# A change to a kernel

A Trainium2 kernel in raw Bass. Each change is traced through the code before it is run; then its result is given, and at the end why.

## The inputs

From the reference program:

~~~python
D_MODEL = 1024
BATCH = 1
SEQ = 256
DEPTH = 2
N_A_LAYERS = DEPTH // 2
N_B_LAYERS = DEPTH - N_A_LAYERS
RMS_EPS = 1e-6
RET_HEADS = D_MODEL // 256
RET_QK_DIM = D_MODEL // RET_HEADS
RET_V_DIM = 2 * D_MODEL // RET_HEADS
RET_IN_WIDTH = 6 * D_MODEL
RET_CHUNK = 128
RET_ROT_BASE = 10000.0
GN_EPS = 1e-6
ATT_HEADS = 16
ATT_HEAD_DIM = D_MODEL // ATT_HEADS
DIL_GROUPS = ((128, 1), (512, 4), (2048, 16))
N_GROUPS = 3
ATT_BLOCK = 128
ROPE_THETA = 500000.0
ROPE_DIMS = ATT_HEAD_DIM // 4
Q_WIDTH = N_GROUPS * ATT_HEADS * ATT_HEAD_DIM
D_FF = 2816
CONV_WIDTH = 3
MEM_LEN = 256
EPS = 1e-6
GLA_HEADS = 4
GLA_DV = 96
GLA_DK = 48
GLA_QK = GLA_HEADS * GLA_DK
GLA_WIDTH = GLA_HEADS * GLA_DV
GLA_GATE_RANK = 16
GLA_TAU = 16.0
GLA_CHUNK = 64
CONV_WIDTH_2 = 256
CONV_K = 3
MLA_HEADS = 6
MLA_NOPE = 64
MLA_ROPE = 32
MLA_V = 64
MLA_Q_RANK = 256
MLA_KV_RANK = 256
MLA_WIDTH = MLA_HEADS * MLA_V
ROPE_BASE = 10000.0
Q_BLOCK = 128
D_MIX = GLA_WIDTH + CONV_WIDTH_2 + MLA_WIDTH
def setup_inputs(seed=0):
    out = dict(first_inputs(seed))
    for name, value in second_inputs(seed + 1).items():
        if name != "x":
            out[name + "_2"] = value
    return out
def setup_inputs(seed=0):
    import zlib
    import numpy as np
    out = dict(_drawn_inputs(seed))
    spreads = {}
    factors = {'kv_norm': 3.264,
     'norm_ffn_post': 2.89,
     'ffn_conv_b': 2.833,
     'norm_mix_2': 4.492,
     'gla_b_gate_2': 44.078,
     'gla_norm_2': 64.0,
     'mla_q_norm_2': 8.0,
     'mla_kv_norm_2': 8.0,
     'norm_xattn_2': 29.041,
     'norm_mem_2': 27.652,
     'norm_final_2': 7.945}
    for name, (base, spread) in spreads.items():
        noise = np.random.default_rng([zlib.crc32(name.encode()), seed]).standard_normal(out[name].shape)
        drawn = base * np.exp(spread * noise) if base else spread * noise
        out[name] = __import__('jax').numpy.asarray(drawn.astype(out[name].dtype))
    for name, factor in factors.items():
        out[name] = (out[name] * factor).astype(out[name].dtype)
    return out
~~~

## The kernel

This version passes the check below. Parts that the changes do not touch are left out, as marked.

~~~python
from contextlib import ExitStack
import numpy as np
import concourse.bass as bass
from concourse import mybir
ALU = mybir.AluOpType
ACT = mybir.ActivationFunctionType
F32 = mybir.dt.float32
F32R = mybir.dt.float32r
I32 = mybir.dt.int32
AX_X = mybir.AxisListType.X
P = 128
SEQ = 256
NT = SEQ // P
D = 1024
KD = D // P
# ... lines 16 to 18 left out
ATT_HEADS, ATT_HD, GROUPS = 16, 64, ((128, 1), (512, 4), (2048, 16))
NG = len(GROUPS)
ROPE_DIMS = ATT_HD // 4
PAIRS = ATT_HEADS // 2
PLACES = ((0, 0), (0, 1), (1, 1), (0, 2), (1, 2), (1, 0))
CLASSES = 2 * NT
CLS = SEQ // CLASSES
assert all(d == 1 or d % CLASSES == 0 for w, d in GROUPS)
DIL_W = SEQ + 2 * CLS
V_PLACES = tuple((h, g) for g in range(NG) for h in range(2))
PW = 2 * NG * ATT_HD
ITEMS = 2 * NG
D_FF = 2816
# ... lines 32 to 35 left out
GLA_H, GLA_DK, GLA_DV, GLA_C, GLA_RANK, GLA_TAU = 4, 48, 96, 64, 16, 16.0
GQK, GV = GLA_H * GLA_DK, GLA_H * GLA_DV
NCHUNK = SEQ // GLA_C
GLA_HALF, GLA_PAIRS = P // 2, GLA_H // 2
CONV = 256
MLA_H, NOPE, MROPE, MV = 6, 64, 32, 64
# ... lines 42 to 44 left out
RANK = 256
# ... lines 46 to 52 left out
CW = 2048
RAW = 3
RING = 3
# ... lines 56 to 58 left out
def weight_blocks():
    r = np.arange
    blocks = []
# ... lines 62 to 66 left out
    def ffn(layer):
        for i in range(FF_TILES):
            cols = np.concatenate([r(P) + i * P + half * D_FF for half in range(2)])
            blocks.append(("block", "ffn_w_up", layer, cols, r(KD)))
            if i % 2 and i > 1:
                blocks.append(("out", "ffn_w_down", layer, r(D), r(2) + i - 3))
        blocks.append(("out", "ffn_w_down", layer, r(D), r(2) + 2 * (UPS - 1)))
    ffn(0)
# ... lines 75 to 84 stand in the diff
    pairs = lambda p, q: np.concatenate([r(P) + CUT[s] + u * P for u in range(2) for s in (p, q)])
    mem = r(MEM_H * MEM_HD)
    for l in range(DEPTH):
        blocks.append(("block", "mem_wk_2", l, mem, r(KD)))
        for cols in (part(9, 10), part(0, 1, 3), part(2)):
# ... lines 90 to 92 left out
        for cols in (part(11, 12), part(4), pairs(5, 7), pairs(6, 8)):
# ... lines 94 to 101 left out
    chunks, starts, at = [], [], 0
    for kind, name, layer, cols, ks in weight_blocks():
        step = 2 if kind == "out" else KD if len(cols) * KD == CW else 4
# ... lines 105 to 118 left out
def shape_tables():
# ... lines 120 to 122 left out
    ident = np.eye(P, dtype=f)
# ... lines 124 to 127 left out
    ang = (n.astype(f)[None, :] * inv[:, None]).astype(f).astype(np.float64)
    cos, sin = np.cos(ang).astype(f), np.sin(ang).astype(f)
    ret = np.concatenate(decay + [cos, sin], axis=1)
    classes = [[n[2 * t + c::CLASSES] for c in range(2)] for t in range(NT)]
    place = np.concatenate([keys for halves in classes for keys in halves])
    def mask(g, queries, keys):
        window, dil = GROUPS[g]
        dist = queries[:, None] - keys[None, :]
        return np.where((dist >= 0) & (dist % dil == 0) & (dist <= window), f(0), f(NEG)).astype(f)
    masks = []
    for qt in range(NT):
        masks.append(mask(0, place[qt * P:(qt + 1) * P], place))
        masks.append(np.concatenate([np.concatenate([mask(g, own, own) for g in ((1, 2), (2, 1))[c]], axis=1)
# ... lines 141 to 150 stand in the diff
    after = (same & (tok[:, None] > tok[None, :])).astype(f)
    inv = (f(1.0) / (f(10000.0) ** (np.arange(0, MROPE, 2, dtype=f) / f(MROPE)))).astype(f)
    sec = np.concatenate(causal + [upto, after, np.broadcast_to(inv, (P, MROPE // 2))], axis=1)
    return ident, np.ascontiguousarray(ret), np.ascontiguousarray(dil), np.ascontiguousarray(sec)
def hybrid_stack(nc, x_in, x_cols_in, wstream, cols_d, rows_in, gate_in, mem_in, mem_cols_in, pos_in, ident_d, ret_in, dil_in, sec_in, out):
    chunks, starts, _ = chunk_plan()
# ... lines 157 to 159 left out
    with ctx:
        def sb(name, shape, dt=F32):
            return ctx.enter_context(nc.sbuf_tensor(name, shape, dt))
        def sem(name):
            return ctx.enter_context(nc.semaphore(name))
        raw = sb("raw", [P, RAW, CW])
        whi = sb("whi", [P, RING, CW], F32R)
        wlo = sb("wlo", [P, RING, CW], F32R)
        x = sb("x", [P, NT, D])
# ... lines 169 to 176 stand in the diff
        tables = sb("tables", [P, 2048])
        wgate = sb("wgate", [GLA_RANK + 1, DEPTH * GQK])
# ... lines 179 to 182 left out
        rstd_row = sb("rstd_row", [P, SEQ])
        arena = sb("arena", [P, 13344])
        sq_sum, rstd, var_eps, half = stat[:, 0:8], stat[:, 8:16], stat[:, 16:24], stat[:, 24:32]
# ... lines 186 to 192 left out
        ones = stat[:, 70:71]
        x_sq, x_rstd, ph_rstd = stat[:, 78:80], stat[:, 80:82], stat[:, 82:84]
# ... lines 195 to 199 left out
        pair = ctx.enter_context(nc.psum_tensor("pair", [P, 2, 2, 512], F32))
        bank = ctx.enter_context(nc.psum_tensor("bank", [P, 4, 512], F32))
        acc = bank[:, :, :].rearrange("p (t n) c -> p t (n c)", t=NT)
        def cut(at, *shape):
            n = int(np.prod(shape))
            v = arena[:, at:at + n]
            if len(shape) == 2:
                v = v.rearrange("p (a b) -> p a b", a=shape[0])
            elif len(shape) == 3:
                v = v.rearrange("p (a b c) -> p a b c", a=shape[0], b=shape[1])
            return v
# ... lines 211 to 224 left out
        f_gelu = [cut(512 + i * SEQ, SEQ) for i in range(2)]
        f_gv = [cut(1024 + i * SEQ, SEQ) for i in range(2)]
# ... lines 227 to 244 stand in the diff
        c_b, c_g = c_bg[:, :, 0:SEQ], c_bg[:, :, SEQ:2 * SEQ]
        c_c, c_u, c_o = (cut(7776 + i * 512, 2, SEQ) for i in range(3))
# ... lines 247 to 264 left out
        upto, after = tables[:, 384:512], tables[:, 512:640]
        inv_freq = tables[:, 640:656]
        rstd_sq = tables[:, 700:956]
        ang, turns, tmp16 = (tables[:, 700 + i * 32:732 + i * 32].rearrange("p (t f) -> p t f", t=NT) for i in range(3))
# ... lines 269 to 288 left out
        tables_in = sem("tables_in")
# ... lines 290 to 293 left out
        hi_ready, lo_ready, chunk_used = sem("hi_ready"), sem("lo_ready"), sem("chunk_used")
        half_used = sem("half_used")
        drained_a = [sem(f"drained_by_act{i}") for i in range(2)]
        drained_v = [sem(f"drained_by_dve{i}") for i in range(2)]
# ... lines 298 to 304 stand in the diff
        x_ready, post_ready = sem("x_ready"), sem("post_ready")
        dve_step, act_step = sem("dve_step"), sem("act_step")
# ... lines 307 to 309 left out
        cross_out, conv_done, gelu_done = sem("cross_out"), sem("conv_done"), sem("gelu_done")
# ... lines 311 to 313 left out
        roped, qk_turned, qk_out = sem("roped"), sem("qk_turned"), sem("qk_out")
        max_ready, exp_done, p_turned = sem("max_ready"), sem("exp_done"), sem("p_turned")
        pt_act, pt_dve = sem("pt_by_act"), sem("pt_by_dve")
# ... lines 317 to 319 left out
        p_weighed, pair_mixed = sem("p_weighed"), sem("pair_mixed")
# ... lines 321 to 326 left out
        q_hi, q_lo = sem("q_hi"), sem("q_lo")
        o_split = sem("o_split")
# ... lines 329 to 336 left out
            def up(self, what, k=1):
                self.n[what] = self.n.get(what, 0) + k
                return self.n[what]
            def at(self, what):
                return self.n.get(what, 0)
            def next_block(self, reader):
                p = self.block % 2
                before = dict(self.by[p])
                self.block += 1
                self.by[p][reader] += 1
                return p, self.by[p][reader], before
# ... lines 348 to 354 left out
        LAST = ATT_HEADS - 1
        def dil_banks(n):
            b = 2 if n == LAST else 0
            return bank[:, b:b + 2, :].rearrange("p a b -> p (a b)")
        def in_place(rows):
            return rows.rearrange("p (r j) -> p r j", r=CLASSES)
        def by_class(rows):
            return rows.rearrange("p (j r) -> p r j", r=CLASSES)
# ... lines 363 to 370 left out
        block = ctx.enter_context(nc.Block())
# ... lines 372 to 416 left out
        def _(pool):
# ... lines 418 to 462 left out
            def group_rsqrt():
                pool.wait_ge(var_ready, w.up("var"))
                pool.tensor_tensor(var_eps[:, 0:NT], sq_sum[:, 0:NT], ffn_eps, ALU.add).then_inc(rstd_step, 1)
# ... lines 466 to 470 left out
            post_rsqrt()
            pool.wait_ge(x_ready, w.up("x", NT))
# ... lines 473 to 479 stand in the diff
            load_gain(2)
            x_rsqrt()
# ... lines 482 to 486 left out
            pool.dma_start(tables[:, 0:656], sec_in).then_inc(tables_in, 16)
# ... lines 488 to 533 left out
        def _(pe):
# ... lines 535 to 539 left out
            def begin_block(reader):
                p, _, before = w.next_block(reader)
                if before["a"]:
                    pe.wait_ge(drained_a[p], before["a"])
                if before["v"]:
                    pe.wait_ge(drained_v[p], before["v"])
# ... lines 546 to 573 stand in the diff
                wd = len(cs)
                first, last = (0, wd) if part is None else (part * wd // 2, (part + 1) * wd // 2)
                left = (KD if len(ks) == 4 else len(ks))
                k = 0
                between = list(between)
# ... lines 579 to 598 left out
            def features(reader, hi, lo, k0=0, lhs_ready=None, between=()):
                p = begin_block(reader)
                between = list(between)
                for k in range(0, KD, 4):
# ... lines 603 to 606 left out
                    for s in range(4):
# ... lines 608 to 624 left out
                        for f in range(4):
                            sl = slice(s * 512 + f * P, s * 512 + (f + 1) * P)
# ... lines 627 to 630 left out
                        if s == 3:
                            mm.then_inc(chunk_used, 1)
# ... lines 633 to 639 stand in the diff
                pe.wait_ge(lo_ready, c + 1)
                slot = c % RING
                if held is not None:
                    order = [("low", k) for k in range(3)] + [i for k in range(KD - 3) for i in (("high", k), ("low", k + 3))] + [("high", k) for k in range(KD - 3, KD)]
                    for step, k in order:
                        (high_row if step == "low" else low_row)(k)
# ... lines 646 to 654 stand in the diff
                    mm.then_inc(chunk_used, 1)
                    w.chunk += 1
                    return
                if merged:
# ... lines 659 to 668 stand in the diff
                        else:
                            mm = product(pair[:, p, f, 0:SEQ], whi[:, slot, sl], wlo[:, slot, sl], ahi[:, k, :], alo[:, k, :], k == 0, k == KD - 1)
                    if k == KD - 1:
                        mm.then_inc(chunk_used, 1)
# ... lines 673 to 675 left out
            def to_model(hi, lo, tiles, first, last, into=None, between=(), tile_ready=None, second_free=None):
                between = list(between)
# ... lines 678 to 789 left out
            def spread_rows():
                pe.wait_ge(x_rstd_ready, w.up("x_rstd", NT))
                for t in range(NT):
                    mm = pe.matmul(bank[:, 0, t * P:(t + 1) * P], x_rstd[:, t:t + 1].to_broadcast([P, P]), ident[:, :], start=True, stop=True)
# ... lines 794 to 801 stand in the diff
                        for part in range(NT):
                            rows = slice(c * CLS + part * CLS // NT, c * CLS + (part + 1) * CLS // NT)
                            mm = pe.matmul(bank[rows, 0, t:t + 1], of_class[:, :, 2 * t + c], x_rstd[:, part:part + 1], start=True, stop=True,
                                           tile_position=(0, rows.start))
                mm.then_inc(rstd_spread, 1)
# ... lines 807 to 862 left out
            def ffn(l):
# ... lines 864 to 866 left out
                for j in range(UPS + 1):
# ... lines 868 to 872 left out
                    if j:
                        i = j - 1
                        to_model(bhi, blo, (2 * (i % 4), 2 * (i % 4) + 1), i == 0, i == UPS - 1,
# ... lines 876 to 903 stand in the diff
                            g = 0 if part == 0 else ((1, 2), (2, 1))[c][part - 1]
                            i = PLACES.index((h, g))
                            rows = slice((i % 2) * ATT_HD, (i % 2 + 1) * ATT_HD)
# ... lines 907 to 915 stand in the diff
                n = 2 * b + h
                pe.wait_ge(p_weighed, 2 * (n + 1))
                for qt in range(NT):
                    for s in range(0, DIL_W, P):
                        mm = pe.transpose(dil_banks(n)[:, qt * 512 + s:qt * 512 + s + P], d_p[n % 2][:, qt * DIL_W + s:qt * DIL_W + s + P], ident[:, :])
                mm.then_inc(p_turned, 1)
            def dil_mix(b):
                pe.wait_ge(pt_act, 2 * (b + 1))
                pe.wait_ge(pt_dve, 2 * (b + 1))
                pe.wait_ge(drained_a[d_vpair[b][0]], d_vpair[b][1])
                if b and b < PAIRS - 1:
                    pe.wait_ge(o_split, b)
                v = d_v[b % 2]
                out_t = [mixed_bank(b)[h * ATT_HD:(h + 1) * ATT_HD, :] for h in range(2)]
                pt = [d_pt[h].rearrange("p (q c) -> p q c", q=NT) for h in range(2)]
                for kt in range(NT):
                    for h in range(2):
                        pe.matmul(out_t[h].rearrange("p (q c) -> p q c", q=NT), v[:, kt, h * ATT_HD:(h + 1) * ATT_HD],
                                  pt[h][:, :, kt * P:(kt + 1) * P], start=kt == 0, stop=False, skip_group_check=True)
                for qt in range(NT):
                    for c in range(2):
                        for h in range(2):
                            item = slice(P + c * P + h * ATT_HD, P + c * P + (h + 1) * ATT_HD)
                            own = slice(qt * P + c * CLS, qt * P + (c + 1) * CLS)
                            mm = pe.matmul(out_t[h][:, own], v[:, qt, item], pt[h][:, qt, SEQ + c * CLS:SEQ + (c + 1) * CLS], start=False,
                                           stop=(qt, c) == (NT - 1, 1), skip_group_check=True)
                mm.then_inc(pair_mixed, 1)
            aside = next_pair()
            keep_warm(aside, 18)
            pe.wait_ge(post_ready, 2 + 4)
            held = []
# ... lines 947 to 980 stand in the diff
                         second_free=None if i else second_free)
            def dil_out(i, t, nb, ending=None):
                slot = (w.chunk + i // 2) % RING
                sl = slice(i % 2 * D + nb * 512, i % 2 * D + (nb + 1) * 512)
# ... lines 985 to 1015 left out
            for l in range(DEPTH):
# ... lines 1017 to 1101 left out
                    if t == NT - 1:
                        mm.then_inc(gla_pe, 1)
# ... lines 1104 to 1110 stand in the diff
                    mm.then_inc(qk_turned, 1)
                def mla_scores(h):
# ... lines 1113 to 1116 left out
                    pe.wait_ge(qk_out, 3 * PAIRS + l * MLA_H + h + 1)
# ... lines 1118 to 1264 left out
        def _(act):
# ... lines 1266 to 1285 left out
            def used(k):
                for _ in range(k):
                    split_hi(w.chunk)
                    w.chunk += 1
                act.wait_ge(chunk_used, w.chunk)
            def passed():
                w.chunk += 1
                act.wait_ge(chunk_used, w.chunk)
            def catch_up():
                split_hi(w.chunk - 1)
# ... lines 1296 to 1330 left out
            def read_block(dst, cs=None, func=ACT.Copy, scale=None):
                p, n, _ = w.next_block("a")
                wd = 512 if cs is None else cs
                if scale is None:
                    ins = act.activation(dst, pair[:, p, :, 0:wd], func)
                else:
                    for t in range(NT):
                        ins = act.activation(dst[:, t, :], pair[:, p, t, 0:wd], func, scale=scale[:, t:t + 1])
                ins.then_inc(drained_a[p], 1)
# ... lines 1340 to 1451 left out
            for k in range(KD):
                if k % 2 == 0:
                    act.wait_ge(turned_lo, w.at("turn") - KD // 2 + k // 2 + 1)
                ins = act.activation(in_place(ahi[:, k, :]), by_class(bank[:, k // 2, (k % 2) * SEQ:(k % 2 + 1) * SEQ]), ACT.Copy,
                               scale=cols[:, COLS["norm_mix_pre"] + KD + k:COLS["norm_mix_pre"] + KD + k + 1])
# ... lines 1457 to 1466 stand in the diff
                shift, total = (last_nmx, last_den) if n == LAST else (nmx, den)
                for qt, sl in enumerate((slice(0, DIL_W), slice(DIL_W, 2 * DIL_W))):
                    act.activation(d_p[n % 2][:, sl], d_p[n % 2][:, sl], ACT.Exp, bias=shift[:, qt:qt + 1],
                                   scale=ATT_HD ** -0.5, accum_out=total[:, qt:qt + 1]).then_inc(exp_done, 1)
            def dil_pt(b, h):
                n = 2 * b + h
                act.wait_ge(p_turned, n + 1)
                act.activation(d_pt[n % 2][:, 0:DIL_W], dil_banks(n)[:, 0:DIL_W], ACT.Copy).then_inc(pt_act, 1)
            def read_values(v):
                p, n, _ = w.next_block("a")
                low, high = slice(0, CLS), slice(CLS, P)
                for t in range(NT):
                    act.activation(v[low, t, 0:2 * P], pair[low, p, t, 0:2 * P], ACT.Copy, scale=ph_rstd[low, t:t + 1]).then_inc(act_step, 1)
                    act.activation(v[high, t, :].rearrange("p (a d) -> p a d", a=3)[:, 0:3:2, :],
                                   pair[high, p, t, 0:2 * P].rearrange("p (a d) -> p a d", a=2), ACT.Copy,
                                   scale=ph_rstd[high, t:t + 1]).then_inc(act_step, 1)
# ... lines 1483 to 1524 stand in the diff
            w.chunk += 1
            dil_pt(c, 1)
# ... lines 1527 to 1535 left out
            for l in range(DEPTH):
# ... lines 1537 to 1616 left out
                ins.then_inc(drained_a[p], 1)
# ... lines 1618 to 1620 left out
                def mla(g):
                    if 0 <= g - 3 < MLA_H:
                        h = g - 3
# ... lines 1624 to 1630 stand in the diff
                        act.wait_ge(max_ready, mla_at(l) + h + 1)
                        for qt, sl in enumerate((slice(0, P), slice(P, 384))):
                            act.activation(m_p[h % 2][:, sl], m_p[h % 2][:, sl], ACT.Exp, bias=nmx[:, qt:qt + 1],
                                           scale=MQK ** -0.5, accum_out=den[:, qt:qt + 1]).then_inc(exp_done, 1)
                    if g >= 5 and g % 2:
                        a = (g - 5) // 2
                        act.wait_ge(mixed, RET_HEADS + l * (MLA_H + MEM_H) + 2 * (a + 1))
# ... lines 1638 to 1753 left out
        def _(dve):
# ... lines 1755 to 1763 left out
            def used(k):
                for _ in range(k):
                    split_lo(w.chunk)
                    w.chunk += 1
                dve.wait_ge(chunk_used, w.chunk)
            def passed():
                w.chunk += 1
                dve.wait_ge(chunk_used, w.chunk)
            def catch_up():
                split_lo(w.chunk - 1)
            def step(ins):
                ins.then_inc(dve_step, 1)
                dve.wait_ge(dve_step, w.up("step"))
# ... lines 1777 to 1969 left out
            def ffn(l):
# ... lines 1971 to 1976 left out
                for i in range(FF_TILES):
# ... lines 1978 to 2007 left out
                    if l and i == 2 * MEM_AT + 1:
# ... lines 2009 to 2011 left out
                        dve.wait_ge(drained_v[p], n)
                        dve.tensor_copy(warm_v, half[:, 0:1]).then_inc(mem_row_ready, 1)
# ... lines 2014 to 2016 left out
                        gv_low(i)
                    if i % 2 and i > 1:
                        used(1)
                add_post()
            ffn(0)
            w.up("spread")
            rows_out([(bhi, blo, 0)], [COLS["kv_norm"]], True, True)
            catch_up()
            for k in range(KD):
# ... lines 2026 to 2040 stand in the diff
                dve.wait_ge(scored, RET_HEADS + n + 1)
                if n and own is None:
# ... lines 2043 to 2053 left out
            def dil_max(b, h):
                n = 2 * b + h
                in_blocks = lambda rows: rows.rearrange("p (q a c) -> p q a c", q=NT, c=P)
                softmax_max(by_rows(dil_banks(n)), in_blocks(d_mask), in_blocks(d_p[n % 2]), ((False, 0, 0, 0), (False, 1, 1, 1)),
                            ATT_HD ** -0.5, n, n - 1 if n >= 2 else 0, (last_mx, last_nmx) if n == LAST else None)
            def dil_pt(b, h):
                n = 2 * b + h
                dve.wait_ge(p_turned, n + 1)
                if n >= 2:
                    dve.wait_ge(pair_mixed, b)
                dve.tensor_copy(d_pt[n % 2][:, DIL_W:2 * DIL_W], dil_banks(n)[:, 512:512 + DIL_W]).then_inc(pt_dve, 1)
            def dil_weigh(b, h):
                n = 2 * b + h
                dve.wait_ge(exp_done, 2 * (n + 1))
                if n:
                    dve.wait_ge(p_weighed, 2 * n)
                step(dve.reciprocal(rden, last_den if n == LAST else den))
                for t in range(NT):
                    sl = slice(t * DIL_W, (t + 1) * DIL_W)
                    dve.tensor_scalar(d_p[n % 2][:, sl], d_p[n % 2][:, sl], rden[:, t:t + 1], None, ALU.mult).then_inc(p_weighed, 1)
            dve.wait_ge(tables_in, 16)
            def dil_osplit(b):
                dve.wait_ge(pair_mixed, b + 1)
                src = in_place(mixed_bank(b))
                dve.tensor_copy(by_class(bhi[:, KD + b, :]), src).then_inc(dve_step, 1)
                dve.wait_ge(dve_step, w.up("step"))
# ... lines 2080 to 2120 stand in the diff
            dil_pt(c, 1)
            split_lo(w.chunk - 2)
            dil_osplit(c)
# ... lines 2124 to 2376 left out
            dve.scalar_tensor_tensor(xn[:, 0, first], x[:, 0, first], x_rstd[:, 0:1], gain_row[:, first], ALU.mult, ALU.mult).then_inc(dve_step, 1)
            dve.wait_ge(x_ssq, NT * (4 + 2 * DEPTH) + 3)
            dve.tensor_scalar(var_eps[:, 0:1], sq_sum[:, 0:1], sq_sum[:, 1:2], EPS, ALU.add, ALU.add).then_inc(rstd_step, 1)
            dve.scalar_tensor_tensor(xn[:, 0, second], x[:, 0, second], x_rstd[:, 0:1], gain_row[:, second], ALU.mult, ALU.mult).then_inc(x_ready, 1)
            dve.wait_ge(x_rstd_ready, NT * (4 + 2 * DEPTH) + 2)
            dve.scalar_tensor_tensor(xn[:, 1, second], x[:, 1, second], x_rstd[:, 1:2], gain_row[:, second], ALU.mult, ALU.mult).then_inc(x_ready, 1)
def kernel(**inputs):
# ... lines 2384 to 2389 stand in the diff
        m = a[name] if layer is None else a[name][layer]
        m = m.reshape(-1, P, m.shape[1])[ks][:, :, cs].transpose(1, 0, 2)
# ... lines 2392 to 2397 left out
    cols = np.concatenate([tile(a["norm_mix_pre"]), tile(a["kv_norm"]), tile(a["norm_ffn_pre"]), tile(a["ret_gn_gain"]),
                           tile(a["norm_mix_2"]), tile(a["norm_xattn_2"]), tile(a["norm_mem_2"]), tile(gla),
                           tile(a["mla_q_norm_2"]), tile(a["mla_kv_norm_2"]), ff, cw], axis=1)
    post, ffp = a["norm_mix_post"], a["norm_ffn_post"]
    rows = np.stack([post[0], ffp[0], post[1], ffp[1], a["norm_final_2"]])
    gate = np.concatenate([a["gla_w_gate_2"], a["gla_b_gate_2"][:, None, :]], axis=1).transpose(1, 0, 2).reshape(GLA_RANK + 1, -1)
    ident, ret, dil, sec = shape_tables()
# ... lines 2405 to 2411 left out
    args = [nc.dram_tensor(k, v.shape, mybir.dt.from_np(v.dtype), kind="ExternalInput").ap() for k, v in arrays.items()]
    args.append(nc.dram_tensor("out_d", (SEQ, D), F32, kind="ExternalOutput").ap())
# ... lines 2414 to 2416 left out
~~~

## The check

Each version is built for the chip and then run in the instruction-level simulator with its race detector on. The run must end, and the outputs must be finite and agree with the reference within bounds. A version can fail by a data race, a semaphore race, a deadlock, NaN or inf, wrong values, a read of memory that it has not written, or a refusal by the build. The simulator fills memory that was never written with NaN and refuses most reads of bytes that still belong to an earlier tile.

## Change 1, to the kernel above

~~~diff
--- before.py
+++ after.py
@@ -75,10 +75,10 @@
     gw = ATT_HEADS * ATT_HD
     for b in range(PAIRS):
         at = lambda places: np.concatenate([r(ATT_HD) + g * gw + (2 * b + h) * ATT_HD for h, g in places])
-        cols = at(PLACES)
-        blocks.append(("block", "att_w_kv", None, cols, r(KD)))
-        blocks.append(("block", "att_w_kv", None, at(V_PLACES) + NG * gw, r(KD)))
-        blocks.append(("block", "att_w_q", 0, cols, r(KD)))
+        tiles = np.concatenate([at(PLACES), at(PLACES) + 2 * NG * gw]).reshape(ITEMS // 2, 2 * P)
+        ups = [("block", "att_w", None, cols, r(KD)) for cols in tiles]
+        values = [("block", "att_w", None, at(V_PLACES) + NG * gw, r(KD))]
+        blocks += ups[:1] + values + ups[1:] if b == 0 else ups + values
     blocks.append(("out", "att_w_o", 0, r(D), r(KD)))
     ffn(1)
     part = lambda *ps: np.concatenate([r(CUT[p], CUT[p + 1]) for p in ps])
@@ -141,10 +141,11 @@
                                      for c, own in enumerate(classes[qt])], axis=0))
     inv = (f(500000.0) ** (-np.arange(0, ROPE_DIMS, 2, dtype=f) / f(ROPE_DIMS))).astype(f)
     ang = (n.astype(f)[:, None] * inv[None, :]).astype(f).astype(np.float64)
-    def by_token(t):
-        t = np.concatenate([t, t], axis=1).astype(f)[place].reshape(NT, P, 1, ROPE_DIMS)
-        return np.broadcast_to(t, (NT, P, ITEMS, ROPE_DIMS)).transpose(1, 0, 2, 3).reshape(P, -1)
-    dil = np.concatenate(masks + [by_token(np.cos(ang)), by_token(np.sin(ang))], axis=1)
+    turn, sway = np.ones((ATT_HD, SEQ), f), np.zeros((ATT_HD, SEQ), f)
+    turn[0:ROPE_DIMS] = np.tile(np.cos(ang).astype(f)[place].T, (2, 1))
+    sway[0:ROPE_DIMS // 2] = -np.sin(ang).astype(f)[place].T
+    sway[ROPE_DIMS // 2:ROPE_DIMS] = np.sin(ang).astype(f)[place].T
+    dil = np.concatenate(masks + [np.tile(turn, (2, 1)), np.tile(sway, (2, 1))], axis=1)
     causal = [np.where((tok[:, None] + qt * P) >= np.arange((qt + 1) * P)[None, :], f(0), f(NEG)).astype(f) for qt in range(NT)]
     same = (tok[:, None] // GLA_C) == (tok[None, :] // GLA_C)
     upto = (same & (tok[:, None] <= tok[None, :])).astype(f)
@@ -169,8 +170,8 @@
         xn = sb("xn", [P, NT, D])
         ahl = sb("ahl", [P, KD, 2, SEQ], F32R)
         ahi, alo = ahl[:, :, 0, :], ahl[:, :, 1, :]
-        bhi = sb("bhi", [P, 2 * KD, SEQ], F32R)
-        blo = sb("blo", [P, 2 * KD, SEQ], F32R)
+        bhl = sb("bhl", [P, 2 * KD, 2, SEQ], F32R)
+        bhi, blo = bhl[:, :, 0, :], bhl[:, :, 1, :]
         ident = sb("ident", [P, P])
         cols = sb("cols", [P, NCOLS])
         gain_row = sb("gain_row", [P, D])
@@ -227,18 +228,16 @@
         f_cross = [cut(1536 + i * 512, 2, SEQ) for i in range(2)]
         f_u = [cut(2560 + i * 512, 2, SEQ) for i in range(2)]
         f_gate = [cut(3584 + i * SEQ, SEQ) for i in range(2)]
-        d_k = cut(0, NT, PW)
-        d_q = cut(768, NT, PW)
+        d_cross = [cut(i * 512, 2, SEQ) for i in range(2)]
+        d_u, d_sway = cut(1024, 2, SEQ), cut(6144, 2, SEQ)
         d_v = [cut(1536 + i * 768, NT, PW) for i in range(2)]
-        d_t = cut(3072, ITEMS, SEQ)
+        d_t = [cut(at, ITEMS, SEQ) for at in (3072, 8448)]
         d_p = [cut(4608 + i * NT * DIL_W, NT * DIL_W) for i in range(2)]
         d_pt = [cut(6912 + i * NT * DIL_W, NT * DIL_W) for i in range(2)]
-        d_rc = cut(9216, NT * ITEMS, ROPE_DIMS)
-        d_rs = cut(9408, NT * ITEMS, ROPE_DIMS)
-        DIL_ROPE = NT * ITEMS * ROPE_DIMS
         d_mask = tables[:, 0:NT * DIL_W]
-        dcos = tables[:, NT * DIL_W:NT * DIL_W + DIL_ROPE].rearrange("p (a b) -> p a b", b=ROPE_DIMS)
-        dsin = tables[:, NT * DIL_W + DIL_ROPE:NT * DIL_W + 2 * DIL_ROPE].rearrange("p (a b) -> p a b", b=ROPE_DIMS)
+        d_rope = tables[:, NT * DIL_W:NT * DIL_W + 2 * SEQ].rearrange("p (a s) -> p a s", a=2)
+        each_tile = lambda rows: rows.unsqueeze(1).to_broadcast([P, 2, SEQ])
+        ROPE_SWAP = [*range(ROPE_DIMS // 2, ROPE_DIMS), *range(ROPE_DIMS // 2), *range(ROPE_DIMS, 32)]
         m_sgg, m_sgm, m_kr = cut(0, NT, GV), cut(768, NT, MLA_W), cut(1536, NT, MROPE)
         m_gqk, m_gv = cut(1600, NT, 400), cut(2400, NT, GV)
         c_bg = cut(1600, 2, 2 * SEQ)
@@ -298,7 +297,7 @@
         turned, turned_hi, turned_lo = sem("turned"), sem("turned_hi"), sem("turned_lo")
         ssq_ready, var_ready, rstd_ready = sem("ssq_ready"), sem("var_ready"), sem("rstd_ready")
         x_ssq, x_rstd_ready = sem("x_ssq"), sem("x_rstd_ready")
-        rstd_spread, spread_out = sem("rstd_spread"), sem("spread_out")
+        rstd_spread, spread_out, phases_out = sem("rstd_spread"), sem("spread_out"), sem("phases_out")
         x_half, gv_ready = sem("x_half"), sem("gv_ready")
         row_hi, row_lo = sem("row_hi"), sem("row_lo")
         rstd_step = sem("rstd_step")
@@ -473,7 +472,7 @@
             load_gain(1)
             raw_rsqrt(D * EPS)
             pool.wait_ge(masked, 2 * RET_HEADS)
-            pool.dma_start(tables[:, 0:NT * DIL_W + 2 * DIL_ROPE], dil_in).then_inc(tables_in, 16)
+            pool.dma_start(tables[:, 0:NT * DIL_W + 2 * SEQ], dil_in).then_inc(tables_in, 16)
             scale_gates(0, 1, FF_TILES - 1)
             post_rsqrt(raw_eps)
             pool.wait_ge(x_ready, w.up("x", NT))
@@ -546,28 +545,6 @@
                 return p
             def in_order(rows, t):
                 return rows[:, t * P:(t + 1) * P]
-            def first_tokens(reader, last_turned, tile=in_order):
-                p = begin_block(reader)
-                wd = len(chunks[w.chunk][2])
-                for half in range(2):
-                    c = w.chunk
-                    pe.wait_ge(lo_ready, c + 1)
-                    slot = c % RING
-                    for step, s in (("high", 0), ("high", 1), ("low", 0), ("high", 2), ("low", 1), ("high", 3), ("low", 2), ("low", 3)):
-                        k = 4 * half + s
-                        (high_row if step == "high" else low_row)(k)
-                        sl = slice(s * wd, (s + 1) * wd)
-                        for t in range(NT):
-                            o = pair[:, p, t, 0:wd]
-                            if step == "high":
-                                pe.matmul(o, tile(bhi[:, k, :], t), whi[:, slot, sl], start=k == 0, stop=False, skip_group_check=True)
-                                pe.matmul(o, tile(bhi[:, k, :], t), wlo[:, slot, sl], start=False, stop=False, skip_group_check=True)
-                            else:
-                                mm = pe.matmul(o, tile(blo[:, k, :], t), whi[:, slot, sl], start=False, stop=k == KD - 1, skip_group_check=True)
-                        if step == "high" and k == 1:
-                            last_turned()
-                    mm.then_inc(chunk_used, 1)
-                    w.chunk += 1
             def tokens(reader, hi, lo, k0=0, lhs_ready=None, between=(), tile=in_order, part=None):
                 p = begin_block(reader)
                 name, layer, cs, ks = chunks[w.chunk]
@@ -633,7 +610,7 @@
                         if s % 2 and between:
                             between.pop(0)()
                     w.chunk += 1
-            def up_tile(held=None, between=(), merged=True):
+            def up_tile(held=None, between=(), merged=True, acts=(ahl, ahl)):
                 p = begin_block("v")
                 between = list(between)
                 c = w.chunk
@@ -646,9 +623,9 @@
                         for f in range(2):
                             sl = slice((2 * k + f) * P, (2 * k + f + 1) * P)
                             if step == "low":
-                                mm = pe.matmul(pair[:, p, f, SEQ:2 * SEQ], wlo[:, slot, sl], ahi[:, k, :], start=k == 0, stop=False, skip_group_check=True)
+                                mm = pe.matmul(pair[:, p, f, SEQ:2 * SEQ], wlo[:, slot, sl], acts[f][:, k, 0, :], start=k == 0, stop=False, skip_group_check=True)
                             else:
-                                both = ahl[:, k, :, :].rearrange("p c s -> p (c s)")
+                                both = acts[f][:, k, :, :].rearrange("p c s -> p (c s)")
                                 mm = pe.matmul(pair[:, p, f, :], whi[:, slot, sl], both, start=False, stop=k == KD - 1, skip_group_check=True)
                         if (step, k) == ("low", 1):
                             held()
@@ -659,10 +636,10 @@
                     for k in range(KD):
                         for f in range(2):
                             sl = slice((2 * k + f) * P, (2 * k + f + 1) * P)
-                            pe.matmul(pair[:, p, f, SEQ:2 * SEQ], wlo[:, slot, sl], ahi[:, k, :], start=k == 0, stop=False, skip_group_check=True)
+                            pe.matmul(pair[:, p, f, SEQ:2 * SEQ], wlo[:, slot, sl], acts[f][:, k, 0, :], start=k == 0, stop=False, skip_group_check=True)
                 for k in range(KD):
-                    both = ahl[:, k, :, :].rearrange("p c s -> p (c s)")
                     for f in range(2):
+                        both = acts[f][:, k, :, :].rearrange("p c s -> p (c s)")
                         sl = slice((2 * k + f) * P, (2 * k + f + 1) * P)
                         if merged:
                             mm = pe.matmul(pair[:, p, f, :], whi[:, slot, sl], both, start=False, stop=k == KD - 1, skip_group_check=True)
@@ -794,8 +771,10 @@
                 mm.then_inc(rstd_spread, 1)
                 w.up("spread")
             def spread_phases():
-                pe.wait_ge(q_lo, 2)
+                pe.wait_ge(q_lo, 4)
                 pe.wait_ge(x_rstd_ready, w.up("x_rstd", NT))
+                for t in range(NT):
+                    pe.matmul(bank[:, 1, t * P:(t + 1) * P], x_rstd[:, t:t + 1].to_broadcast([P, P]), ident[:, :], start=True, stop=True)
                 of_class = ident[:, :].rearrange("p (j r) -> p j r", r=CLASSES)
                 for t in range(NT):
                     for c in range(2):
@@ -876,28 +855,20 @@
                                  tile_ready=lambda s: pe.wait_ge(gv_lo, base + 2 * i + s + 1))
                 w.up("gv", FF_TILES)
             ffn(0)
-            def dil_turn(b):
-                pe.wait_ge(roped, 4 * (b + 1))
-                if b:
-                    pe.wait_ge(pt_act, 2 * b)
-                    pe.wait_ge(pt_dve, 2 * b)
-                for r in range(3):
-                    for i in range(2):
-                        src, tile = (d_k, 2 * r + i) if 2 * r + i < 3 else (d_q, 2 * r + i - 3)
-                        for t in range(NT):
-                            mm = pe.transpose(bank[:, r, (i * NT + t) * P:(i * NT + t + 1) * P],
-                                              src[:, t, tile * P:(tile + 1) * P], ident[:, :])
-                    mm.then_inc(qk_turned, 1)
             def dil_scores(b, h):
                 n = 2 * b + h
-                flat = dil_banks(n)
+                flat, keys_queries = dil_banks(n), d_t[b % 2]
                 if h == 0:
                     pe.wait_ge(qk_out, 3 * (b + 1))
-                elif n < LAST:
+                if n == LAST:
+                    pe.wait_ge(o_split, b)
+                elif n:
                     pe.wait_ge(pt_act, n)
                     pe.wait_ge(pt_dve, n)
                 else:
-                    pe.wait_ge(o_split, b)
+                    pe.wait_ge(q_lo, KD)
+                    pe.wait_ge(spread_out, w.at("spread"))
+                    pe.wait_ge(phases_out, 1)
                 for qt in range(NT):
                     for part in range(3):
                         for c in range(2):
@@ -907,9 +878,9 @@
                             own = slice(qt * P + c * CLS, qt * P + (c + 1) * CLS)
                             scores = by_rows(flat)[c * CLS:(c + 1) * CLS, qt]
                             if g == 0:
-                                pe.matmul(scores[:, 0:2, :], d_t[rows, 3 + i // 2, own], d_t[rows, i // 2, :], start=True, stop=True)
+                                pe.matmul(scores[:, 0:2, :], keys_queries[rows, 3 + i // 2, own], keys_queries[rows, i // 2, :], start=True, stop=True)
                             else:
-                                mm = pe.matmul(scores[:, 2, (part - 1) * CLS:part * CLS], d_t[rows, 3 + i // 2, own], d_t[rows, i // 2, own],
+                                mm = pe.matmul(scores[:, 2, (part - 1) * CLS:part * CLS], keys_queries[rows, 3 + i // 2, own], keys_queries[rows, i // 2, own],
                                                start=True, stop=True)
                 mm.then_inc(scored, 1)
             def dil_pturn(b, h):
@@ -947,34 +918,25 @@
             turn_rows(added, (0, 2, 0), aside, held)
             d_vpair = {}
             for b in range(PAIRS):
-                at = {i: nothing for i in range(12)}
+                def step(does, h, c=b - 1):
+                    return (lambda: does(c) if h is None else does(c, h)) if b else nothing
                 if b == 0:
-                    at[5] = spread_phases
+                    up_tile(held[0], acts=(bhl, bhl))
+                    tokens("a", bhi, blo, between=[nothing, nothing, nothing, spread_phases])
+                    pe.wait_ge(q_lo, KD)
+                else:
+                    up_tile(acts=(bhl, bhl), between=[nothing, nothing, nothing, step(dil_scores, 0)])
+                value_block = w.block - 1
+                up_tile(acts=(bhl, ahl))
+                up_tile(acts=(ahl, ahl), between=[step(dil_pturn, 0), nothing, nothing, step(dil_scores, 1)])
                 if b:
-                    c = b - 1
-                    at[2] = lambda c=c: dil_turn(c)
-                    at[4] = lambda c=c: dil_scores(c, 0)
-                    at[7] = lambda c=c: dil_pturn(c, 0)
-                    at[9] = lambda c=c: dil_scores(c, 1)
-                if b >= 2:
-                    at[0] = lambda c=b - 2: dil_pturn(c, 1)
-                    at[2] = lambda c=b - 2: (dil_mix(c), dil_turn(c + 1))
-                steps = [at[i] for i in range(12)]
-                if b == 0:
-                    first_tokens("a", held[0])
-                else:
-                    tokens("a", bhi, blo, between=steps[0:4])
-                tokens("a", bhi, blo, between=steps[4:8])
-                p = (w.block - 1) % 2
-                d_vpair[b] = (p, w.by[p]["a"])
-                if b == 0:
-                    pe.wait_ge(q_lo, KD)
-                tokens("a", ahi, alo, between=steps[8:12])
+                    tokens("a", bhi, blo, between=[nothing, nothing, step(dil_pturn, 1), step(dil_mix, None)])
+                    value_block = w.block - 1
+                d_vpair[b] = (value_block % 2, w.by[value_block % 2]["a"])
             c = PAIRS - 1
             second_free = []
             into = summed_in_pairs(second_free)
-            steps = [lambda: dil_pturn(c - 1, 1), lambda: (dil_mix(c - 1), dil_turn(c)), lambda: (dil_scores(c, 0), dil_scores(c, 1)),
-                     nothing]
+            steps = [lambda: dil_scores(c, 0), lambda: dil_scores(c, 1), nothing, nothing]
             for i in range(2):
                 pe.wait_ge(o_split, 2 * (i + 1))
                 to_model(bhi, blo, (KD + 2 * i, KD + 2 * i + 1), i == 0, False, into, steps[2 * i:2 * i + 2],
@@ -1104,7 +1066,7 @@
                 def mla_turn(h):
                     if h == 0:
                         pe.wait_ge(gla_dve, gd + 7)
-                        pe.wait_ge(roped, 4 * PAIRS + 4 * (l + 1))
+                        pe.wait_ge(roped, 4 * (l + 1))
                     for s, src in enumerate((m_q, m_k)):
                         for t in range(NT):
                             mm = pe.transpose(bank[0:MQK, 0, (s * NT + t) * P:(s * NT + t + 1) * P], src[:, t, h, :], ident[:, :])
@@ -1457,10 +1419,9 @@
                 if k % 2:
                     ins.then_inc(q_hi, 1)
             row_squares(added)
-            def qk_copy(b):
-                for r in range(3):
-                    act.wait_ge(qk_turned, 3 * b + r + 1)
-                    act.activation(d_t[:, 2 * r:2 * r + 2, :], bank[:, r, :], ACT.Copy).then_inc(qk_out, 1)
+            def dil_cross():
+                p, n, _ = w.next_block("v")
+                act.activation(d_cross[p], pair[:, p, :, SEQ:2 * SEQ], ACT.Copy).then_inc(cross_out, 1)
             def dil_exp(b, h):
                 n = 2 * b + h
                 act.wait_ge(max_ready, n + 1)
@@ -1483,42 +1444,44 @@
                     act.activation(v[high, t, P:2 * P], pair[low, p, t, 2 * P:3 * P], ACT.Copy, scale=ph_rstd[low, t:t + 1]).then_inc(act_step, 1)
                     ins = act.activation(v[low, t, 2 * P:3 * P], pair[high, p, t, 2 * P:3 * P], ACT.Copy, scale=ph_rstd[high, t:t + 1])
                     ins.then_inc(drained_a[p] if t == NT - 1 else act_step, 1)
+            def phases():
+                act.wait_ge(rstd_spread, w.up("spread"))
+                act.activation(ph_rstd, bank[:, 0, 0:NT], ACT.Copy).then_inc(phases_out, 1)
+                act.activation(in_place(rstd_row[:, :]), by_class(bank[:, 1, 0:SEQ]), ACT.Copy).then_inc(spread_out, 1)
+                act.wait_ge(phases_out, 1)
             for b in range(PAIRS):
                 c = b - 1
-                if b >= 2:
-                    dil_pt(b - 2, 1)
-                used(1)
-                if b:
-                    qk_copy(c)
-                used(1)
+                passed()
+                dil_cross()
+                catch_up()
                 if b == 0:
                     used(1)
-                    act.wait_ge(rstd_spread, w.up("spread"))
-                    act.activation(ph_rstd, bank[:, 0, 0:NT], ACT.Copy).then_inc(spread_out, 1)
-                    act.wait_ge(spread_out, w.at("spread"))
-                read_block(d_k, PW, scale=ph_rstd)
-                if b:
+                    passed()
+                    phases()
+                    read_values(d_v[0])
+                    catch_up()
+                else:
                     dil_exp(c, 0)
-                if b:
-                    used(1)
-                passed()
+                passed()
+                dil_cross()
+                catch_up()
                 if b:
                     dil_pt(c, 0)
-                catch_up()
-                if b >= 2:
-                    act.wait_ge(pair_mixed, b - 1)
-                read_values(d_v[b % 2])
-                used(1)
+                passed()
+                dil_cross()
+                catch_up()
                 if b:
                     dil_exp(c, 1)
-                passed()
-                read_block(d_q, PW, scale=ph_rstd)
-                catch_up()
+                    used(1)
+                    dil_pt(c, 1)
+                    passed()
+                    catch_up()
+                    if b >= 2:
+                        act.wait_ge(pair_mixed, b - 1)
+                    read_values(d_v[b % 2])
             c = PAIRS - 1
-            dil_pt(c - 1, 1)
-            qk_copy(c)
+            dil_exp(c, 0)
             used(1)
-            dil_exp(c, 0)
             dil_exp(c, 1)
             used(1)
             dil_pt(c, 0)
@@ -1624,7 +1587,7 @@
                         act.wait_ge(p_turned, mla_at(l) + h + 1)
                         act.activation(m_pt[h % 2], bank[:, 2, 0:384], ACT.Copy).then_inc(pt_act, 1)
                     if g < MLA_H:
-                        act.wait_ge(qk_turned, 3 * PAIRS + l * MLA_H + g + 1)
+                        act.wait_ge(qk_turned, l * MLA_H + g + 1)
                         act.activation(m_t[g % 2][0:MQK, :], bank[0:MQK, 0, :], ACT.Copy).then_inc(qk_out, 1)
                     if 0 <= g - 1 < MLA_H:
                         h = g - 1
@@ -2026,15 +1989,21 @@
                 dve.wait_ge(q_hi, k // 2 + 1)
                 low_half(alo[:, k, :], bank[:, k // 2, (k % 2) * SEQ:(k % 2 + 1) * SEQ], ahi[:, k, :],
                          COLS["norm_mix_pre"] + KD + k, True).then_inc(q_lo, 1)
-            def rope(buf, p, n):
-                v = buf.rearrange("p t (i d) -> p (t i) d", d=ATT_HD)
-                dve.wait_ge(drained_a[p], n)
-                dve.tensor_tensor(d_rc, v[:, :, 0:ROPE_DIMS], dcos, ALU.mult).then_inc(dve_step, 1)
-                dve.tensor_tensor(d_rs, v[:, :, 0:ROPE_DIMS], dsin, ALU.mult).then_inc(dve_step, 1)
-                dve.wait_ge(dve_step, w.up("step", 2))
-                h = ROPE_DIMS // 2
-                dve.tensor_tensor(v[:, :, 0:h], d_rc[:, :, 0:h], d_rs[:, :, h:2 * h], ALU.subtract).then_inc(roped, 1)
-                dve.tensor_tensor(v[:, :, h:2 * h], d_rc[:, :, h:2 * h], d_rs[:, :, 0:h], ALU.add).then_inc(roped, 1)
+            drawn = []
+            def dil_sum():
+                p, n, _ = w.next_block("v")
+                dve.wait_ge(cross_out, w.up("cross"))
+                dve.tensor_tensor(d_u, pair[:, p, :, 0:SEQ], d_cross[p], ALU.add).then_inc(drained_v[p], 1)
+                drawn[:] = [drained_v[p], n]
+            def dil_rope(b, j):
+                tiles = d_t[b % 2][:, 2 * j:2 * j + 2, :]
+                dve.wait_ge(*drawn)
+                dve.stream_shuffle(d_sway, d_u, ROPE_SWAP).then_inc(dve_step, 1)
+                dve.tensor_tensor(tiles, d_u, each_tile(d_rope[:, 0, :]), ALU.mult).then_inc(dve_step, 1)
+                dve.wait_ge(dve_step, w.up("step", 2) - 1)
+                dve.tensor_tensor(d_sway, d_sway, each_tile(d_rope[:, 1, :]), ALU.mult).then_inc(dve_step, 1)
+                dve.wait_ge(dve_step, w.up("step"))
+                dve.tensor_tensor(tiles, tiles, d_sway, ALU.add).then_inc(qk_out, 1)
             top, top_neg = mx, nmx
             def softmax_max(src, mask, dst, parts, scale, n, prior, own=None):
                 mx, nmx = own or (top, top_neg)
@@ -2080,41 +2049,49 @@
                 dve.tensor_tensor(by_class(blo[:, KD + b, :]), src, by_class(bhi[:, KD + b, :].bitcast(F32)), ALU.subtract).then_inc(o_split, 1)
             for b in range(PAIRS):
                 c = b - 1
-                if b >= 2:
-                    dil_pt(b - 2, 1)
-                used(1)
-                used(1)
-                p, n, _ = w.next_block("a")
-                if b:
-                    dil_max(c, 0)
-                rope(d_k, p, n)
-                if b:
-                    dil_weigh(c, 0)
-                used(1)
+                passed()
                 if b >= 2:
                     dil_osplit(b - 2)
-                passed()
-                w.next_block("a")
+                dil_sum()
+                if b == 0:
+                    catch_up()
+                    used(1)
+                    passed()
+                    w.next_block("a")
+                    dve.wait_ge(spread_out, w.up("spread"))
+                    step(dve.tensor_tensor(d_rope, d_rope, each_tile(rstd_row[:, :]), ALU.mult))
+                    dil_rope(0, 0)
+                else:
+                    dil_max(c, 0)
+                    dil_rope(b, 0)
+                    dil_weigh(c, 0)
+                catch_up()
+                passed()
+                dil_sum()
+                dil_rope(b, 1)
                 if b:
                     dil_pt(c, 0)
                 catch_up()
                 passed()
+                dil_sum()
                 if b:
                     dil_max(c, 1)
-                catch_up()
-                passed()
-                p, n, _ = w.next_block("a")
+                dil_rope(b, 2)
                 if b:
                     dil_weigh(c, 1)
-                rope(d_q, p, n)
-                catch_up()
+                catch_up()
+                if b:
+                    used(1)
+                    dil_pt(c, 1)
+                    passed()
+                    w.next_block("a")
+                    catch_up()
             c = PAIRS - 1
-            dil_pt(c - 1, 1)
             dil_osplit(c - 1)
+            dil_max(c, 0)
+            dil_weigh(c, 0)
             used(1)
-            dil_max(c, 0)
             dil_max(c, 1)
-            dil_weigh(c, 0)
             dil_weigh(c, 1)
             w.chunk += 2
             dil_pt(c, 0)
@@ -2384,6 +2361,7 @@
     import concourse.bacc as bacc
     from concourse.bass_utils import run_bass_kernel_spmd as run
     a = {k: np.ascontiguousarray(v) for k, v in inputs.items()}
+    a["att_w"] = np.concatenate([a["att_w_kv"], a["att_w_q"][0]], axis=1)
     chunks, starts, total = chunk_plan()
     stream = np.empty(total, np.float32)
     for (name, layer, cs, ks), at in zip(chunks, starts):
~~~

### Trace

**1. Hunks, in order.**
- weight_blocks: per pair, three 256-wide blocks from `att_w` plus one value block (value is second at b=0, last otherwise).
- shape_tables: `turn`/`sway` replace the per-token tables in `dil`.
- `bhl` packs bhi/blo.
- Arena: `d_cross`, `d_u`, `d_sway`, two `d_t`; `d_rope` in tables.
- New semaphore `phases_out`; Pool's dma length becomes 768 + 512.
- PE: `first_tokens` removed, `up_tile` takes `acts`, `spread_phases` also fills bank 1, `dil_turn` removed, new `dil_scores` waits, new pair schedule, `mla_turn` count changes.
- ACT: `dil_cross`, `phases`, new order, MLA `qk_turned` count.
- DVE: `dil_sum`, `dil_rope`, new order with `w.up("spread")`.
- Host: `att_w`.

**2. Weights.** PW = 6·64 = 384. PLACES and the query columns give 768 columns, reshaped to 3 rows of 256, and 256·8 = 2048 = CW, so one chunk each. The value block has 384 columns, so step 4 and two chunks. `a["att_w"]` puts K (3·1024), V (3·1024), then Q; queries at `2 * NG * gw` and values at `NG * gw` match. Five chunks per pair. At b=0 ACT does passed, used(1), passed, passed, passed = 5; later pairs give passed three times, then used(1) and passed = 5. DVE has the same counts. Closed.

**3. Arena and tables.** CLS = 64 and DIL_W = 384. d_cross 0–1024, d_u 1024–1536, d_v 1536–3072, d_t[0] 3072–4608, d_p 4608–6144, d_sway 6144–6656, d_pt 6912–8448, d_t[1] 8448–9984, below 13344. No overlap among them. The tables end at 1280 of 2048; `dil` has 768 + 256 + 256 columns. bhl has the bytes of bhi plus blo.

**4. Rotation.** Does the shuffle give the right partners? `ROPE_SWAP` is 8..15, 0..7, 16..31. Within 32 partitions rows 0–7 receive 8–15 and the reverse. sway is −sin on 0–7, +sin on 8–15 and zero above; turn is cos then one. That is the rotation, and `np.tile(..., (2, 1))` covers both 64-row halves of a 128-row tile. All DVE operands lie in SBUF from partition 0 except the `dil_sum` input: one PSUM operand and one SBUF operand, which is legal under the one-PSUM-input rule stated by the Trainium skill's "PSUM — Partial Sum Buffer".

**5. DVE hazards in dil_rope.** Shuffle and multiply add two to dve_step; `w.up("step", 2) - 1` needs the shuffle, the first issued on a strict FIFO engine. The final add waits for all steps. The shuffle reading d_u waits `drawn`, the drained_v value of the sum. Each read-after-write has its wait.

**6. PSUM sharing of `pair`.** ACT reads columns 256–511 and DVE reads 0–255 of one bank. Is that a collision? DVE waits `cross_out` at `w.up("cross")`, after ACT's read; PE's next use waits `drained_v[p]`, which follows. Ordered.

**7. spread_phases.** It writes banks 0 and 1 after `q_lo` reaches 4, so the turned columns k = 0..3 in those banks are consumed (DVE waited `q_hi` for them too). Bank 1 holds x_rstd by natural token; the ACT copy with in_place/by_class puts token 4j+r at r·64+j, the order of `place`. `dil_scores(0, 0)` waits `spread_out` and `phases_out` before overwriting banks 0–1. For later n, `pt_act` and `pt_dve` of n protect the same banks; n = 15 uses banks 2–3 and waits o_split 7.

**8. d_t reuse.** At b=2, `dil_rope` writes d_t[0], read by scores of pair 0. DVE has by then run `dil_max(0, 1)` with `scored`, so those reads are done. d_t[1] follows likewise.

**9. The spread counter.** Each engine counts spreads on its own `w`. PE: spread_rows ends with `mm.then_inc(rstd_spread, 1)` and `w.up("spread")`. ACT's `phases` waits `rstd_spread` at `w.up("spread")`, and increments spread_out exactly once; the ph_rstd copy now goes to phases_out. So the phases still add one to spread_out, as the old `ACT.Copy).then_inc(spread_out, 1)` did.

On DVE, the unchanged lines after the first FFN read `ffn(0)`, `w.up("spread")`, `rows_out(...)`. The old attention loop on DVE had no spread wait, so this bare increment, with no wait, looks like the skip over the phases spread, keeping the DVE count right for later FFNs. The hunk offsets agree that nothing changed there: −1624/+1587 and −2026/+1989 both differ by 37.

The new DVE code adds `dve.wait_ge(spread_out, w.up("spread"))` at b=0. What number does it wait for? Take s spreads before the phases. If ffn(0)'s own spread was counted inside ffn, the DVE count is s before the bare line, s+1 after it, and s+2 at the new wait. After `phases`, spread_out is s+1.

**10. Who could supply the missing increment?** The next spread belongs to ffn(1), after every pair. PE must first pass `dil_scores(0, 0)`, which waits `qk_out` 3; qk_out is incremented only by `dil_rope`, behind the DVE wait. DVE also never splits later chunks, so PE halts on `lo_ready`. ACT then halts on chunk_used. Nothing can move: a closed deadlock.

**11. Does a hidden line rescue it?** DVE's FFN spread counting is in left-out lines. If the bare increment counted ffn(0)'s spread instead, the new wait would be s+1 and satisfied. But the old DVE path would then have had no printed count for the phases. Should the uncounted phases be made up in a left-out line, the extra increment would put any later DVE spread wait one too high instead. Only a DVE that never counted the phases escapes.

**12. Removed waits.** `roped` is now incremented only for MLA and its wait drops 4·PAIRS; `qk_turned` drops 3·PAIRS; `qk_out` still gains 3 per pair, so `3 * PAIRS + ...` holds. `dil_mix` waits `drained_a[d_vpair]`, recorded by `value_block`, consistent for b=0 and later.

**13. Weighing.** Data paths and bank waits close. The doubled DVE spread count, bare line plus new wait, is the one fault found, and its hang would be met in the first pair on every schedule. The forecast is a deadlock, with uncertainty only from the left-out FFN counting.

Verdict before the run: it deadlocks (chance of passing: 27 in 100).

### Result

The version deadlocked.

~~~text
DeadlockException: Deadlock detected!
simulate(): machine quiescent with 9 timeline(s) still parked — deadlock:
  Core 0: DVE waits for ACT, ACT waits for PE, PE waits for DVE.
  The program has branches, so an instruction said to be still to come may never run.
  Core 0: DVE is stuck at I-11121 (TensorTensor, kernel.py:2062): spread_out (Sem146) is 2 and must be >= 3. ACT I-9535 (Activation, kernel.py:1306) would add 1, but comes 230 instructions after I-9189, where ACT is stuck; 2 more instructions would add to it.
  Core 0: ACT is stuck at I-9189 (Activation, kernel.py:1424): chunk_used (Sem131) is 70 and must be >= 71. PE I-3232 (Matmult, kernel.py:645) would add 1, but comes 32 instructions after I-3200, where PE is stuck; 127 more instructions would add to it.
  Core 0: PE is stuck at I-3200 (EventSemaphore, just before kernel.py:639): drained_by_dve0 (Sem135) is 15 and must be >= 16. DVE I-11134 (TensorTensor, kernel.py:1996) would add 1, but comes 8 instructions after I-11121, where DVE is stuck; 35 more instructions would add to it.
  Core 0: SP is stuck at I-122 (DMACopy, kernel.py:385): lo_ready (Sem130) is 70 and must be >= 71. DVE I-11131 (TensorTensor, kernel.py:1724) would add 1, but comes 6 instructions after I-11121, where DVE is stuck; 127 more instructions would add to it.
  Core 0: PL is stuck at I-468 (Te
~~~

## Trying a fix

Step 9 found this. DVE, with `spread` already 2 through the kept bare `w.up("spread")`, waits for 3; `spread_out` is 2. ACT at `chunk_used` 70 of 71 and PE at `drained_by_dve0` 15 of 16 follow. The new wait must read the count, not raise it.

~~~diff
--- before.py
+++ after.py
@@ -2059,5 +2059,5 @@
                     passed()
                     w.next_block("a")
-                    dve.wait_ge(spread_out, w.up("spread"))
+                    dve.wait_ge(spread_out, w.at("spread"))
                     step(dve.tensor_tensor(d_rope, d_rope, each_tile(rstd_row[:, :]), ALU.mult))
                     dil_rope(0, 0)
~~~

The wait becomes 2, which `phases` supplies after its `rstd_row` copy, so DVE can scale `d_rope` and drain the blocks. DVE then carries 2 into `ffn(1)`, as before the change. The new risk is a fault hidden behind the hang: the remaining attention schedule has not run, and `ffn(1)` may count `cross_out` in a left-out way. The printed waits appear consistent, so passing is likely. Chance of passing: 84 in 100.

The patched version passed the check.

The run confirms that a threshold of 2 is met, and the check found no second fault behind the hang; no chip ran the patched version. The patch cures the fault: DVE still waits for the `rstd_row` copy before it scales `d_rope`, and nothing is given up. Removing the bare count after `ffn(0)` instead would give the same threshold at this wait; whether the left-out body of `rows_out` uses the count is not shown. The forecast's worry about `cross_out` was a guess at left-out lines and did not come true.

## Why change 1 failed

A wait must not ask for more increments than can occur before it. `wait_ge` blocks until the semaphore reaches the threshold it is given, and here that threshold comes from a count that each engine's code keeps for itself. Before the change DVE had no spread wait in its pair loop, so the bare count after `ffn(0)` stepped over the phases spread and kept later thresholds right. Once that spread has a real wait, one of the two must stop counting.

Engines synchronise only through semaphores, so a chip would also hang (not run).

The trace in hindsight. The trace's forecast of a deadlock was right. Step 9 decided it: s+2 wanted against s+1, with s=1. Step 10 misplaces PE: "PE halts on `lo_ready`" is false, because PE was held at `drained_by_dve0`, and SP is the one shown waiting for `lo_ready`. Its ACT stop on `chunk_used` was right. Step 10's "incremented only by `dil_rope`" is too wide: ACT's MLA copy into `m_t` also increments `qk_out`, but after all the pairs, so the conclusion stands. Steps 9 and 11 rested on left-out FFN counting lines; the threshold of 3 in the message, and the pass of the patched version with 2, settle the doubt, as `ffn(0)` had its own count.

To carry over. When a change gives an engine a real wait on a counted event, look for an earlier bare count that skipped that same event on that engine, and recompute the threshold against the increments that can precede it.
